# ReLU followed by a sum over the last axis, in float32

A Trainium2 kernel in Tile, and a series of changes to it. Each change is traced through the code, then its result is given.

The kernel views `x` as 16384 rows of 1024 and loads seven blocks of 16 rows per partition from the sync queue into three rotating buffers `bufs`, each load with its own semaphore in `sems.loads`. For most rows scalar clamps in place and raises `sems.act`, and vector waits for that count, sums into `res` and raises `sems.dve`; other rows are clamped and summed by one instruction on either engine. When a buffer is reused, its first load waits for the `sems.dve` count stored in `freed`. The last 16 rows per partition arrive in smaller loads, and one row is summed in pieces whose partial sums lie beside the last piece in `last`. Three stores on sync wait for counts of `sems.act` and `sems.dve`, after which sync clears the load and compute semaphores and takes `sems.stored` back to zero.

## The reference

~~~python
import numpy as np
def setup_inputs():
    batch, seq, dim = 32, 512, 1024
    return {
        "x": np.random.randn(batch, seq, dim).astype(np.float32),
    }
def reference(x: np.ndarray) -> np.ndarray:
    relu_x = np.maximum(x, 0)
    return np.sum(relu_x, axis=-1).astype(np.float32)
import numpy as _np_drawn
_drawn = setup_inputs
def setup_inputs():
    _np_drawn.random.seed(223192317)
    return _drawn()
~~~

## The kernel

This version passes the check below.

~~~python
import concourse.bass as bass
import concourse.tile as tile
from concourse import mybir
F32 = mybir.dt.float32
RELU = mybir.ActivationFunctionType.Relu
MAX, ADD = mybir.AluOpType.max, mybir.AluOpType.add
P = 128
ROWS = 16
NBUF = 3
TWO = [[16], [16], [16], [8, 8], [8, 8], [7, 7], []]
ACT = [0, 0, 0, 0, 0, 2, 9]
DVE = [0, 0, 0, 0, 0, 0, 7]
TAIL = [8, 4]
START_PIECE, END_PIECE = 280, 260
PIECES = [240, 244]
EARLY = 1
def kernel_body(tc: tile.TileContext, x: bass.AP, out: bass.AP):
    nc = tc.nc
    sems = Semaphores(tc)
    tc.close()
    tc.compile()
    nc.cur_bb = nc.bb_map[tc.start_bb_name]
    body = nc.cur_bb.bb.instructions
    ends = list(body)
    body.clear()
    n_stores = relu_sum(nc, sems, x, out)
    body.extend(ends)
    nc.cur_bb = nc.bb_map[tc.start_bb_name + "_end"]
    nc.cur_bb.bb.instructions.clear()
    nums = sorted(s.num for s in (*sems.loads, sems.act, sems.dve))
    cleared = range(nums[0], nums[-1] + 1)
    assert len(cleared) == len(nums)
    nc.sync.sem_clear(cleared)
    nc.sync.wait_ge(sems.stored, 16 * n_stores).then_inc(sems.stored, -16 * n_stores)
    open_without_barrier(tc, EARLY)
class Semaphores:
    def __init__(self, tc: tile.TileContext):
        n = len(TWO) + len(TAIL) + 2 + len(PIECES)
        self.loads = [tc.alloc_semaphore(f"load{i}") for i in range(n)]
        self.act = tc.alloc_semaphore("act")
        self.dve = tc.alloc_semaphore("dve")
        self.stored = tc.alloc_semaphore("stored")
def relu_sum(nc, sems: Semaphores, x: bass.AP, out: bass.AP):
    x_flat = x.flatten_outer_dims()
    N, D = x_flat.shape
    NT = N // P
    NB = len(TWO)
    assert N == P * NT == P * ROWS * (NB + 1)
    assert sum(TAIL) == ROWS - 4 and START_PIECE + END_PIECE + sum(PIECES) == D
    bufs = [nc.alloc_sbuf_tensor(f"io{i}", [P, ROWS, D], F32) for i in range(NBUF)]
    res = nc.alloc_sbuf_tensor("res", [P, NT], F32)
    extra = len(PIECES) + 1
    parts = [
        nc.alloc_sbuf_tensor(f"piece{i}", [P, w + extra * (i + 1 == len(PIECES))], F32)
        for i, w in enumerate(PIECES)
    ]
    N1 = P * ROWS
    xf = x_flat[:N1].rearrange("(p m) d -> p m d", p=P)
    xv = x_flat[N1:].rearrange("(p m) d -> p m d", p=P)
    o_flat = out.rearrange("b s -> (b s)")
    of = o_flat[:N1].rearrange("(p m) -> p m", p=P)
    ov = o_flat[N1:].rearrange("(p m) -> p m", p=P)
    def rows(m, n):
        if m < ROWS:
            return xf[:, m : m + n, :]
        return xv[:, m - ROWS : m - ROWS + n, :]
    def sums(m, n):
        if m < ROWS:
            return of[:, m : m + n], res[:, m : m + n]
        return ov[:, m - ROWS : m - ROWS + n], res[:, m : m + n]
    n_load = n_act = n_dve = n_store = 0
    def load(dst, src, after=None):
        nonlocal n_load
        dma = nc.sync.dma_start(out=dst, in_=src)
        if after:
            dma.wait_op(sems.dve, after[1], "sem-ge")
        dma.then_inc(sems.loads[n_load], 16)
        n_load += 1
        return sems.loads[n_load - 1]
    def store(m, n, act, dve):
        nonlocal n_store
        dst, src = sums(m, n)
        nc.sync.wait_ge(sems.act, act)
        nc.sync.dma_start(out=dst, in_=src).wait_op(sems.dve, dve, "sem-ge").then_inc(
            sems.stored, 16
        )
        n_store += 1
    def clamp(ap, loaded):
        nonlocal n_act
        if n_act == 0:
            nc.scalar.preload_act_table(RELU).wait_op(loaded, 16, "sem-ge")
            loaded = None
        i = nc.scalar.activation(out=ap, in_=ap, func=RELU)
        if loaded is not None:
            i.wait_op(loaded, 16, "sem-ge")
        i.then_inc(sems.act, 1)
        n_act += 1
    def total(ap, m, n):
        nonlocal n_dve
        nc.vector.tensor_reduce(
            out=res[:, m : m + n], in_=ap, axis=mybir.AxisListType.X, op=ADD
        ).wait_op(sems.act, n_act, "sem-ge").then_inc(sems.dve, 1)
        n_dve += 1
    def act_row(ap, accum_out, loaded):
        nonlocal n_act
        i = nc.scalar.activation(out=ap, in_=ap, func=RELU, accum_out=accum_out)
        if loaded is not None:
            i.wait_op(loaded, 16, "sem-ge")
        i.then_inc(sems.act, 1)
        n_act += 1
    def dve_row(ap, accum_out, loaded):
        nonlocal n_dve
        i = nc.vector.tensor_scalar(
            out=ap,
            in0=ap,
            scalar1=0.0,
            scalar2=None,
            op0=MAX,
            op1=ADD,
            accum_out=accum_out,
        )
        if loaded is not None:
            i.wait_op(loaded, 16, "sem-ge")
        i.then_inc(sems.dve, 1)
        n_dve += 1
    freed = []
    m = 0
    for j in range(NB):
        buf = bufs[j % NBUF]
        loaded = load(buf[:, :, :], rows(m, ROWS), j >= NBUF and freed[j - NBUF])
        c = 0
        act_waits = dve_waits = loaded
        for n in TWO[j]:
            clamp(buf[:, c : c + n, :], act_waits)
            total(buf[:, c : c + n, :], m + c, n)
            act_waits = None
            c += n
        for _ in range(ACT[j]):
            act_row(buf[:, c, :], res[:, m + c : m + c + 1], act_waits)
            act_waits = None
            c += 1
        for _ in range(DVE[j]):
            dve_row(buf[:, c, :], res[:, m + c : m + c + 1], dve_waits)
            dve_waits = None
            c += 1
        assert c == ROWS
        freed.append((n_act, n_dve))
        m += ROWS
    buf = bufs[NB % NBUF]
    c = 0
    for n in TAIL:
        loaded = load(
            buf[:, c : c + n, :], rows(m, n), None if c else freed[NB - NBUF]
        )
        for i in range(n):
            if i % 2 == 0 or (n == 8 and i == 7):
                act_row(buf[:, c, :], res[:, m : m + 1], loaded if i == 0 else None)
            else:
                dve_row(buf[:, c, :], res[:, m : m + 1], loaded if i == 1 else None)
            c += 1
            m += 1
    flat = buf[:, :, :].rearrange("p c d -> p (c d)")
    src = rows(m, 4).rearrange("p c d -> p (c d)")
    at = c * D
    split = 2 * D
    b = split + START_PIECE
    end = split + D - END_PIECE
    last, w = parts[-1], PIECES[-1]
    others = [last[:, w + i : w + i + 1] for i in range(extra)]
    loaded = load(flat[:, at : at + b], src[:, :b])
    act_row(buf[:, c, :], res[:, m : m + 1], loaded)
    sums_act = n_act
    dve_row(buf[:, c + 1, :], res[:, m + 1 : m + 2], loaded)
    sums_dve = n_dve
    dve_row(flat[:, at + split : at + b], others[0], None)
    loaded = load(flat[:, at + end : at + 4 * D], src[:, end:])
    act_row(buf[:, c + 3, :], res[:, m + 3 : m + 4], loaded)
    dve_row(flat[:, at + end : at + 3 * D], others[1], loaded)
    arrived = []
    for part, n in zip(parts, PIECES):
        arrived.append(load(part[:, :n], src[:, b : b + n]))
        b += n
    assert b == end
    store(0, ROWS, *freed[0])
    store(ROWS, NT - ROWS - 2, sums_act, sums_dve)
    for i in range(len(PIECES) - 1):
        dve_row(parts[i][:, :], others[2 + i], arrived[i])
    nc.vector.wait_ge(arrived[-1], 16)
    nc.vector.tensor_scalar(
        out=last[:, :],
        in0=last[:, :],
        scalar1=0.0,
        scalar2=None,
        op0=MAX,
        op1=ADD,
        accum_out=res[:, NT - 2 : NT - 1],
    ).wait_op(sems.dve, n_dve, "sem-ge").then_inc(sems.dve, 1)
    n_dve += 1
    store(NT - 2, 2, n_act, n_dve)
    return n_store
def open_without_barrier(tc: tile.TileContext, n_loads: int):
    SP = mybir.EngineType.SP
    blocks = tc.nc.main_func.blocks
    opening = blocks[0].instructions
    body = next(b for b in blocks if b.name == tc.start_bb_name).instructions
    for i in list(opening):
        if isinstance(i, (mybir.InstDrain, mybir.InstEventSemaphore)):
            opening.remove(i)
    loads = [i for i in body if i.engine == SP][:n_loads]
    for i in loads:
        assert isinstance(i, mybir.InstDMACopy)
        body.remove(i)
    at = next(n for n, i in enumerate(opening) if i.engine == SP)
    opening[at:at] = loads
_INS = ['x']
_OUTS = [((32, 512), 'float32')]
def kernel(**inputs):
    import numpy as _np
    import concourse.bacc as _bacc
    import concourse.tile as _tile
    from concourse import mybir as _mybir
    from concourse.bass_utils import run_bass_kernel_spmd as _run
    nc = _bacc.Bacc("TRN2", target_bir_lowering=False, num_devices=1)
    arrays, args = {}, []
    for name in _INS:
        a = _np.ascontiguousarray(inputs[name])
        if a.dtype.kind in "iu":
            a = a.astype(_np.int64)
        arrays[f"in_{name}_dram"] = a
        args.append(nc.dram_tensor(f"in_{name}_dram", a.shape, _mybir.dt.from_np(a.dtype), kind="ExternalInput").ap())
    for i, (shape, dtype) in enumerate(_OUTS):
        dt = _mybir.dt.from_np(_np.dtype(dtype))
        args.append(nc.dram_tensor(f"out_{i}_dram", shape, dt, kind="ExternalOutput").ap())
    with _tile.TileContext(nc) as tc:
        kernel_body(tc, *args)
    r = _run(nc, [arrays], core_ids=[0])
    got = tuple(r.results[0][f"out_{i}_dram"] for i in range(len(_OUTS)))
    return got[0]
~~~

## The check

Each version is built for the chip and then run in the instruction-level simulator with its race detector on. The run must end, and the outputs must be finite and agree with the reference within bounds. A version can fail by a data race (a PSUM bank conflict among them), a semaphore race, a deadlock, NaN or inf, wrong values, a read of memory that it has not written, or a refusal by the build. The simulator fills memory that was never written with NaN and refuses most reads of bytes that still belong to an earlier tile. Tile gives a tile its slot at its first write; tiles of one tag take their slots in the order in which the code first writes them, while other ready work may be reordered; a deadlock over slots is found when the kernel is built.

## Change 1, to the kernel above

~~~diff
--- before.py
+++ after.py
@@ -14,6 +14,8 @@
 START_PIECE, END_PIECE = 280, 260
 PIECES = [240, 244]
 EARLY = 1
+SHARE = 2
+HARD = 3
 def kernel_body(tc: tile.TileContext, x: bass.AP, out: bass.AP):
     nc = tc.nc
     sems = Semaphores(tc)
@@ -27,18 +29,23 @@
     body.extend(ends)
     nc.cur_bb = nc.bb_map[tc.start_bb_name + "_end"]
     nc.cur_bb.bb.instructions.clear()
-    nums = sorted(s.num for s in (*sems.loads, sems.act, sems.dve))
-    cleared = range(nums[0], nums[-1] + 1)
-    assert len(cleared) == len(nums)
-    nc.sync.sem_clear(cleared)
+    nc.sync.wait_ge(sems.pool, 1)
+    nc.sync.sem_clear(span(*sems.hard))
+    nc.sync.sem_clear(span(sems.act, sems.dve, sems.pool))
     nc.sync.wait_ge(sems.stored, 16 * n_stores).then_inc(sems.stored, -16 * n_stores)
     open_without_barrier(tc, EARLY)
+def span(*sems):
+    nums = sorted(s.num for s in sems)
+    assert nums[-1] - nums[0] + 1 == len(nums)
+    return range(nums[0], nums[-1] + 1)
 class Semaphores:
     def __init__(self, tc: tile.TileContext):
-        n = len(TWO) + len(TAIL) + 2 + len(PIECES)
+        n = len(TWO) + 1 + len(TAIL) + 2 + len(PIECES)
         self.loads = [tc.alloc_semaphore(f"load{i}") for i in range(n)]
+        self.soft, self.hard = self.loads[HARD:], self.loads[:HARD]
         self.act = tc.alloc_semaphore("act")
         self.dve = tc.alloc_semaphore("dve")
+        self.pool = tc.alloc_semaphore("pool")
         self.stored = tc.alloc_semaphore("stored")
 def relu_sum(nc, sems: Semaphores, x: bass.AP, out: bass.AP):
     x_flat = x.flatten_outer_dims()
@@ -71,7 +78,12 @@
     n_load = n_act = n_dve = n_store = 0
     def load(dst, src, after=None):
         nonlocal n_load
-        dma = nc.sync.dma_start(out=dst, in_=src)
+        if n_load >= HARD:
+            if n_load == HARD:
+                nc.gpsimd.wait_ge(sems.loads[1], 16)
+            dma = nc.gpsimd.dma_start(out=dst, in_=src, single_packet=True)
+        else:
+            dma = nc.sync.dma_start(out=dst, in_=src)
         if after:
             dma.wait_op(sems.dve, after[1], "sem-ge")
         dma.then_inc(sems.loads[n_load], 16)
@@ -127,7 +139,13 @@
     m = 0
     for j in range(NB):
         buf = bufs[j % NBUF]
-        loaded = load(buf[:, :, :], rows(m, ROWS), j >= NBUF and freed[j - NBUF])
+        if j == 1:
+            n = ROWS - SHARE
+            first = load(buf[:, :n, :], rows(m, n))
+            loaded = load(buf[:, n:, :], rows(m + n, SHARE))
+            nc.scalar.wait_ge(first, 16)
+        else:
+            loaded = load(buf[:, :, :], rows(m, ROWS), j >= NBUF and freed[j - NBUF])
         c = 0
         act_waits = dve_waits = loaded
         for n in TWO[j]:
@@ -197,6 +215,13 @@
     ).wait_op(sems.dve, n_dve, "sem-ge").then_inc(sems.dve, 1)
     n_dve += 1
     store(NT - 2, 2, n_act, n_dve)
+    nc.gpsimd.wait_ge(sems.act, n_act)
+    nc.gpsimd.wait_ge(sems.dve, n_dve - 1)
+    for sem in sems.loads[HARD:n_load]:
+        nc.gpsimd.wait_ge(sem, 16)
+    nc.gpsimd.dma_reset(span(*sems.soft))
+    nc.gpsimd.sem_clear(span(*sems.soft))
+    nc.gpsimd.sem_inc(sems.pool, 1)
     return n_store
 def open_without_barrier(tc: tile.TileContext, n_loads: int):
     SP = mybir.EngineType.SP
~~~

The second block's load is split in two, loads from the fourth on move to the gpsimd queue, and gpsimd resets and clears `sems.soft` at the end before raising `sems.pool`. Two things are to be checked: whether `clamp` of the second block starts only after both of its loads land, and whether every wait on a `sems.soft` semaphore has passed before gpsimd clears it.

`first` is `sems.loads[1]`, for fourteen rows, and `loaded` is `sems.loads[2]`, for the last two. On scalar, `nc.scalar.wait_ge(first, 16)` stands in front of the activation from `clamp`, and that activation carries the wait on `loaded`, since `n_act` is already 1. The clamp starts after both loads.

`sems.soft` is `sems.loads[3]` to `sems.loads[13]`. gpsimd waits for 29 on `sems.act`, which covers scalar's waits. On vector `n_dve` ends at 26. Increment 25 belongs to `dve_row(parts[i][:, :], others[2 + i], arrived[i])`; behind it come `nc.vector.wait_ge(arrived[-1], 16)`, on `sems.loads[13]`, and the reduction that gives 26.

`nc.gpsimd.wait_ge(sems.dve, n_dve - 1)` passes at 25. gpsimd's own wait on `sems.loads[13]` shows that the load has landed, not that vector has passed its wait. `nc.gpsimd.sem_clear(span(*sems.soft))` can therefore set the count to 0 with vector still in front of that wait, and no load raises it again.

Verdict: it fails with a semaphore race.

Result: the version failed with a semaphore race.

~~~text
SemaphoreRace: Pool (I-178) clears semaphore 113:load13 from 16 to 0 and is not ordered after DVE (I-160)'s wait for it >= 16, which this update can make false again: on hardware the wait may pass before that, after it, or never.
~~~

## Change 2, to the kernel above

This one passes the check and is taken as given; a later change starts from it.

~~~diff
--- before.py
+++ after.py
@@ -7,13 +7,14 @@
 P = 128
 ROWS = 16
 NBUF = 3
-TWO = [[16], [16], [16], [8, 8], [8, 8], [7, 7], []]
+TWO = [[16], [8, 8], [16], [8, 8], [8, 8], [7, 7], []]
 ACT = [0, 0, 0, 0, 0, 2, 9]
 DVE = [0, 0, 0, 0, 0, 0, 7]
 TAIL = [8, 4]
 START_PIECE, END_PIECE = 280, 260
 PIECES = [240, 244]
 EARLY = 1
+COUNTS = [15, 14, 13, 12, 8, 4, 2, 1]
 def kernel_body(tc: tile.TileContext, x: bass.AP, out: bass.AP):
     nc = tc.nc
     sems = Semaphores(tc)
@@ -35,7 +36,7 @@
     open_without_barrier(tc, EARLY)
 class Semaphores:
     def __init__(self, tc: tile.TileContext):
-        n = len(TWO) + len(TAIL) + 2 + len(PIECES)
+        n = len(TWO) + len(TAIL) + 3 + len(PIECES) + len(COUNTS)
         self.loads = [tc.alloc_semaphore(f"load{i}") for i in range(n)]
         self.act = tc.alloc_semaphore("act")
         self.dve = tc.alloc_semaphore("dve")
@@ -49,6 +50,7 @@
     assert sum(TAIL) == ROWS - 4 and START_PIECE + END_PIECE + sum(PIECES) == D
     bufs = [nc.alloc_sbuf_tensor(f"io{i}", [P, ROWS, D], F32) for i in range(NBUF)]
     res = nc.alloc_sbuf_tensor("res", [P, NT], F32)
+    scratch = nc.alloc_sbuf_tensor("scratch", [16, 128], F32)
     extra = len(PIECES) + 1
     parts = [
         nc.alloc_sbuf_tensor(f"piece{i}", [P, w + extra * (i + 1 == len(PIECES))], F32)
@@ -123,7 +125,7 @@
             i.wait_op(loaded, 16, "sem-ge")
         i.then_inc(sems.dve, 1)
         n_dve += 1
-    freed = []
+    freed, probes = [], []
     m = 0
     for j in range(NB):
         buf = bufs[j % NBUF]
@@ -146,6 +148,10 @@
         assert c == ROWS
         freed.append((n_act, n_dve))
         m += ROWS
+        if j == 3:
+            for i, k in enumerate(COUNTS):
+                w = 5 + i
+                probes.append(load(scratch[:k, 16 * i : 16 * i + w], x_flat[:k, :w]))
     buf = bufs[NB % NBUF]
     c = 0
     for n in TAIL:
@@ -181,6 +187,8 @@
         arrived.append(load(part[:, :n], src[:, b : b + n]))
         b += n
     assert b == end
+    for sem in probes:
+        nc.sync.wait_ge(sem, 16)
     store(0, ROWS, *freed[0])
     store(ROWS, NT - ROWS - 2, sums_act, sums_dve)
     for i in range(len(PIECES) - 1):
~~~

## Change 3, to the kernel above

~~~diff
--- before.py
+++ after.py
@@ -139,7 +139,12 @@
             act_row(buf[:, c, :], res[:, m + c : m + c + 1], act_waits)
             act_waits = None
             c += 1
-        for _ in range(DVE[j]):
+        for k in range(DVE[j]):
+            if j == 6 and k == 0:
+                nc.gpsimd.tensor_scalar(out=buf[:, c, :],in0=buf[:, c, :],scalar1=0.0,scalar2=None,op0=MAX).wait_op(dve_waits, 16, "sem-ge").then_inc(sems.act, 1)
+                n_act += 1
+                c += 1
+                continue
             dve_row(buf[:, c, :], res[:, m + c : m + c + 1], dve_waits)
             dve_waits = None
             c += 1
~~~

In the seventh block, the first row of the vector engine's share is clamped in place by gpsimd, which increments `sems.act`, and `dve_row` is skipped for it. Two things are to be checked: whether that row's column of `res` is written before the store reads it, and whether counts of `sems.act`, now raised by two engines, still imply the work their waiters need.

gpsimd's `tensor_scalar` has no `accum_out`, and `continue` skips `dve_row`. Row 9 of the seventh block is clamped, but its column of `res`, number 96 + 9 = 105, receives no sum, while `store(ROWS, NT - ROWS - 2, sums_act, sums_dve)` reads columns 16 to 125. That is one fault, and it is met only when this store is issued, behind the counts of the last rows.

The other is met earlier. gpsimd's instruction waits for the seventh block's load alone, and that load waits for `sems.dve` at `freed[3][1]`, which is 5. With 5 raised, vector's next instruction is the first `total` of the fifth block, waiting for `sems.act` at 6.

Scalar's clamp of that half is meant to supply 6. If scalar is still in it, `sems.act` stands at 5, the seventh load lands, and gpsimd's increment makes 6. Vector then sums rows that are not yet clamped. No line puts gpsimd's increment behind vector's wait, so count 6 no longer names scalar's work.

Verdict: it fails with a semaphore race.

Result: the version failed with a semaphore race.

~~~text
SemaphoreRace: Pool (I-122) increments semaphore 113:act from 17 to 18 and is not ordered after DVE (I-102)'s wait for it >= 6, which can be met by Activation (I-101) (incremented it to 6) and also by this update: on hardware the wait may pass after either.
~~~

## Change 4, on top of change 2

~~~diff
--- before.py
+++ after.py
@@ -7,7 +7,7 @@
 P = 128
 ROWS = 16
 NBUF = 3
-TWO = [[16], [8, 8], [16], [8, 8], [8, 8], [7, 7], []]
+TWO = [[16], [16], [16], [8, 8], [8, 8], [7, 7], []]
 ACT = [0, 0, 0, 0, 0, 2, 9]
 DVE = [0, 0, 0, 0, 0, 0, 7]
 TAIL = [8, 4]
@@ -129,7 +129,18 @@
     m = 0
     for j in range(NB):
         buf = bufs[j % NBUF]
-        loaded = load(buf[:, :, :], rows(m, ROWS), j >= NBUF and freed[j - NBUF])
+        if j == 2:
+            loaded = load(buf[:, :8, :], rows(m, 8))
+            half = sems.loads[n_load]
+            n_load += 1
+        else:
+            loaded = load(buf[:, :, :], rows(m, ROWS), j >= NBUF and freed[j - NBUF])
+        if j == 0:
+            nc.scalar.dma_start(out=bufs[2][:, 8:, :], in_=rows(2 * ROWS + 8, 8)).wait_op(
+                loaded, 16, "sem-ge"
+            ).then_inc(sems.loads[3], 16)
+        if j == 2:
+            nc.scalar.wait_ge(half, 16)
         c = 0
         act_waits = dve_waits = loaded
         for n in TWO[j]:
~~~

The second block returns to one clamp, and the third block's load is split, its upper eight rows loaded from the scalar queue once the first block lands. Two things are to be checked: whether `sems.loads[3]` is the semaphore that `half` names and no other load uses, and whether the third block's `clamp` runs only after both halves of `bufs[2]` have landed.

At `j == 0` one load has been counted, and the scalar queue's transfer names `sems.loads[3]` directly. The second block takes index 1. At `j == 2`, `load` takes index 2 and leaves `n_load` at 3; `half` is then `sems.loads[3]`, and `n_load += 1` steps past it. The fourth block takes 4, the small loads 5 to 12 and the rest 13 to 21, so all 22 are used and index 3 belongs to one transfer only.

`bufs[2][:, 8:, :]` is filled from `rows(2 * ROWS + 8, 8)` and `buf[:, :8, :]` from `rows(m, 8)` with `m` at 32, so rows 32 to 47 are each loaded once. No earlier block uses `bufs[2]`, so neither half needs a free buffer. On scalar, `nc.scalar.wait_ge(half, 16)` precedes the clamp, whose activation waits for `loaded`, index 2. The clamp sees both halves.

The vector sum waits for that clamp's count, 3, and the last store waits for all counts, so scalar's wait on index 3 has passed before sync's clear.

Verdict: it passes the check.

Result: the version passed the check.

## Change 5, on top of change 4

~~~diff
--- before.py
+++ after.py
@@ -7,7 +7,7 @@
 P = 128
 ROWS = 16
 NBUF = 3
-TWO = [[16], [16], [16], [8, 8], [8, 8], [7, 7], []]
+TWO = [[16], [8, 8], [16], [8, 8], [8, 8], [7, 7], []]
 ACT = [0, 0, 0, 0, 0, 2, 9]
 DVE = [0, 0, 0, 0, 0, 0, 7]
 TAIL = [8, 4]
@@ -159,10 +159,6 @@
         assert c == ROWS
         freed.append((n_act, n_dve))
         m += ROWS
-        if j == 3:
-            for i, k in enumerate(COUNTS):
-                w = 5 + i
-                probes.append(load(scratch[:k, 16 * i : 16 * i + w], x_flat[:k, :w]))
     buf = bufs[NB % NBUF]
     c = 0
     for n in TAIL:
~~~

The second block is clamped and summed in two halves, and the small loads into `scratch` are no longer issued, while their semaphores and the loop over `probes` remain. Two things are to be checked: whether the counts in `freed` match the increments after the second block is halved, and whether `Semaphores` and the final `sem_clear` stay consistent with semaphores no load uses.

The second block now runs `clamp` and `total` twice, so `freed` holds (1, 1), (3, 3), (4, 4), (6, 6), (8, 8), (12, 10) and (21, 17). The loads that reuse a buffer take the vector entry: the fourth to seventh blocks wait for 1, 3, 4 and 6, and the tail waits for 8. Each is the last `total` of the block that held the buffer, and that `total` waited for its clamp. The counts match.

`COUNTS` still has eight entries, so `Semaphores` allocates 7 + 2 + 3 + 2 + 8 = 22. The transfers use indices 0 to 13, with 3 for the scalar queue's half; 14 to 21 stay 0. They are part of `sems.loads`, so `nums` holds 24 numbers without a gap and the assertion holds. Clearing a semaphore at 0 changes nothing.

`probes` is empty, so its loop emits no wait. Every used load semaphore has a waiter on scalar or vector ahead of an increment that the last store awaits, at 30 on `sems.act` and 27 on `sems.dve`.

Verdict: it passes the check.

Result: the version passed the check.

## Change 6, on top of change 4

~~~diff
--- before.py
+++ after.py
@@ -7,7 +7,7 @@
 P = 128
 ROWS = 16
 NBUF = 3
-TWO = [[16], [16], [16], [8, 8], [8, 8], [7, 7], []]
+TWO = [[16], [8, 8], [16], [8, 8], [8, 8], [7, 7], []]
 ACT = [0, 0, 0, 0, 0, 2, 9]
 DVE = [0, 0, 0, 0, 0, 0, 7]
 TAIL = [8, 4]
@@ -198,8 +198,6 @@
         arrived.append(load(part[:, :n], src[:, b : b + n]))
         b += n
     assert b == end
-    for sem in probes:
-        nc.sync.wait_ge(sem, 16)
     store(0, ROWS, *freed[0])
     store(ROWS, NT - ROWS - 2, sums_act, sums_dve)
     for i in range(len(PIECES) - 1):
~~~

The second block is clamped and summed in two halves, and sync no longer waits on the semaphores in `probes`, whose loads are still issued. Two things are to be checked: whether the counts in `freed` match the increments after the second block is halved, and whether each load into `scratch` is ordered before the `sem_clear` that covers its semaphore.

The second block runs `clamp` and `total` twice, so `freed[1]` is (3, 3) and the entries behind it are (4, 4), (6, 6), (8, 8), (12, 10) and (21, 17). The load that reuses `bufs[1]` waits for `sems.dve` at 3, the second half's sum. The counts match the increments.

The small loads take `sems.loads[5]` to `sems.loads[12]`, since index 3 went to the scalar queue's half and the fourth block took 4. Each raises its semaphore to 16 when its data has landed. Scalar and vector never wait on these eight, and the diff deletes sync's waits on them. In front of `nc.sync.sem_clear(cleared)` sync waits only for counts of `sems.act` and `sems.dve`, and no increment of either follows from a load into `scratch`.

The Trainium skill's page "DMA: Bandwidth & Descriptors" states that completion is not FIFO per issuing engine. The increments of `sems.loads[5]`, the lowest of the eight, can arrive after the clear and leave a count behind.

Verdict: it fails with a semaphore race.

Result: the version failed with a semaphore race.

~~~text
SemaphoreRace: SP (I-173) clears semaphore 105:load5 from 16 to 0 but is not ordered after these increments of it, which may then land after it:
  SP (I-104) (incremented it to 16)
~~~

## Change 7, to the kernel above

~~~diff
--- before.py
+++ after.py
@@ -14,6 +14,7 @@
 START_PIECE, END_PIECE = 280, 260
 PIECES = [240, 244]
 EARLY = 1
+SOFT = (2, 3, 4, 5)
 def kernel_body(tc: tile.TileContext, x: bass.AP, out: bass.AP):
     nc = tc.nc
     sems = Semaphores(tc)
@@ -27,16 +28,22 @@
     body.extend(ends)
     nc.cur_bb = nc.bb_map[tc.start_bb_name + "_end"]
     nc.cur_bb.bb.instructions.clear()
-    nums = sorted(s.num for s in (*sems.loads, sems.act, sems.dve))
-    cleared = range(nums[0], nums[-1] + 1)
-    assert len(cleared) == len(nums)
-    nc.sync.sem_clear(cleared)
+    nc.sync.wait_ge(sems.pool, 1)
+    nc.sync.sem_clear(span(sems.act, sems.dve, sems.pool, *sems.hard))
     nc.sync.wait_ge(sems.stored, 16 * n_stores).then_inc(sems.stored, -16 * n_stores)
     open_without_barrier(tc, EARLY)
+def span(*sems):
+    nums = sorted(s.num for s in sems)
+    assert nums[-1] - nums[0] + 1 == len(nums)
+    return range(nums[0], nums[-1] + 1)
 class Semaphores:
     def __init__(self, tc: tile.TileContext):
         n = len(TWO) + len(TAIL) + 2 + len(PIECES)
-        self.loads = [tc.alloc_semaphore(f"load{i}") for i in range(n)]
+        self.soft = [tc.alloc_semaphore(f"load{i}") for i in SOFT]
+        self.hard = [tc.alloc_semaphore(f"load{i}") for i in range(n) if i not in SOFT]
+        soft, hard = iter(self.soft), iter(self.hard)
+        self.loads = [next(soft if i in SOFT else hard) for i in range(n)]
+        self.pool = tc.alloc_semaphore("pool")
         self.act = tc.alloc_semaphore("act")
         self.dve = tc.alloc_semaphore("dve")
         self.stored = tc.alloc_semaphore("stored")
@@ -146,6 +153,13 @@
         assert c == ROWS
         freed.append((n_act, n_dve))
         m += ROWS
+    nc.gpsimd.wait_ge(sems.act, freed[SOFT[-1]][0])
+    nc.gpsimd.wait_ge(sems.dve, freed[SOFT[-1]][1])
+    for j in SOFT:
+        nc.gpsimd.wait_ge(sems.loads[j], 16)
+    nc.gpsimd.dma_reset(span(*sems.soft))
+    nc.gpsimd.sem_clear(span(*sems.soft))
+    nc.gpsimd.sem_inc(sems.pool, 1)
     buf = bufs[NB % NBUF]
     c = 0
     for n in TAIL:
~~~

The semaphores of the loads in `SOFT` are allocated apart, and gpsimd resets and clears them after the sixth block, raising `sems.pool` for sync's final clear; the loads stay on sync. Two things are to be checked: whether every wait on `sems.soft` has passed before gpsimd clears it, and whether `span` receives contiguous semaphore numbers at each call.

`sems.soft` is `sems.loads[2]` to `sems.loads[5]`. Only scalar waits on them besides gpsimd: the first `clamp` of the third to sixth blocks carries the wait, the last of these being scalar's increment 8. gpsimd waits for `freed[5]`, which is (11, 9), and scalar reaches 11 only past those clamps. gpsimd then waits for 16 on all four semaphores, so the loads' increments are in as well. `dma_reset` and `sem_clear` follow these waits on gpsimd, and no wait on a soft semaphore remains.

The four soft semaphores are allocated first, then the nine in `sems.hard`, then `pool`, `act` and `dve`, then `stored`. `span(*sems.soft)` gets four numbers in a row. `span(sems.act, sems.dve, sems.pool, *sems.hard)` gets the next twelve, and sorting removes the effect of argument order. Both assertions hold.

Sync's clear of `act` and `dve` stands behind `nc.sync.wait_ge(sems.pool, 1)`, and gpsimd raises `pool` after its own waits on those two, so that clear takes no count from gpsimd.

Verdict: it passes the check.

Result: the version passed the check.

## Change 8, on top of change 7

~~~diff
--- before.py
+++ after.py
@@ -78,7 +78,10 @@
     n_load = n_act = n_dve = n_store = 0
     def load(dst, src, after=None):
         nonlocal n_load
-        dma = nc.sync.dma_start(out=dst, in_=src)
+        if n_load in SOFT:
+            dma = nc.gpsimd.dma_start(out=dst, in_=src, single_packet=True)
+        else:
+            dma = nc.sync.dma_start(out=dst, in_=src)
         if after:
             dma.wait_op(sems.dve, after[1], "sem-ge")
         dma.then_inc(sems.loads[n_load], 16)
~~~

The loads whose index is in `SOFT` are issued from gpsimd with `single_packet=True` instead of from sync. Two things are to be checked: whether each gpsimd load still waits until its buffer in `bufs` has been read by the earlier block, and whether all four loads and every wait on their semaphores are finished before `dma_reset` and `sem_clear` on `sems.soft`.

`freed` begins (1, 1), (2, 2), (3, 3). The third block's load has no wait, and `bufs[2]` is unused before it. The fourth, fifth and sixth blocks reuse `bufs[0]`, `bufs[1]` and `bufs[2]`; `dma.wait_op(sems.dve, after[1], "sem-ge")` is attached to the gpsimd transfer as it was to sync's, with 1, 2 and 3. Each of those counts is the single `total` of the block that held the buffer, and that `total` waited for the clamp. Scalar and vector are both done with the buffer.

gpsimd issues the four loads in the block loop and then waits for `sems.act` at 11 and `sems.dve` at 9. Those are the sixth block's final counts, and scalar's waits on the four soft semaphores stand ahead of its increment 8 or earlier. `for j in SOFT:` then waits for 16 on each of the four, so all transfers have landed.

`dma_reset` and `sem_clear` come behind these waits on the same engine. `nc.gpsimd.sem_inc(sems.pool, 1)` follows and lets sync pass to its own clear.

Verdict: it passes the check.

Result: the version passed the check.

## Change 9, on top of change 8

~~~diff
--- before.py
+++ after.py
@@ -14,7 +14,8 @@
 START_PIECE, END_PIECE = 280, 260
 PIECES = [240, 244]
 EARLY = 1
-SOFT = (2, 3, 4, 5)
+SHARE = 2
+HARD = 3
 def kernel_body(tc: tile.TileContext, x: bass.AP, out: bass.AP):
     nc = tc.nc
     sems = Semaphores(tc)
@@ -29,7 +30,8 @@
     nc.cur_bb = nc.bb_map[tc.start_bb_name + "_end"]
     nc.cur_bb.bb.instructions.clear()
     nc.sync.wait_ge(sems.pool, 1)
-    nc.sync.sem_clear(span(sems.act, sems.dve, sems.pool, *sems.hard))
+    nc.sync.sem_clear(span(*sems.hard))
+    nc.sync.sem_clear(span(sems.act, sems.dve, sems.pool))
     nc.sync.wait_ge(sems.stored, 16 * n_stores).then_inc(sems.stored, -16 * n_stores)
     open_without_barrier(tc, EARLY)
 def span(*sems):
@@ -38,14 +40,12 @@
     return range(nums[0], nums[-1] + 1)
 class Semaphores:
     def __init__(self, tc: tile.TileContext):
-        n = len(TWO) + len(TAIL) + 2 + len(PIECES)
-        self.soft = [tc.alloc_semaphore(f"load{i}") for i in SOFT]
-        self.hard = [tc.alloc_semaphore(f"load{i}") for i in range(n) if i not in SOFT]
-        soft, hard = iter(self.soft), iter(self.hard)
-        self.loads = [next(soft if i in SOFT else hard) for i in range(n)]
-        self.pool = tc.alloc_semaphore("pool")
+        n = len(TWO) + 1 + len(TAIL) + 2 + len(PIECES)
+        self.loads = [tc.alloc_semaphore(f"load{i}") for i in range(n)]
+        self.soft, self.hard = self.loads[HARD:], self.loads[:HARD]
         self.act = tc.alloc_semaphore("act")
         self.dve = tc.alloc_semaphore("dve")
+        self.pool = tc.alloc_semaphore("pool")
         self.stored = tc.alloc_semaphore("stored")
 def relu_sum(nc, sems: Semaphores, x: bass.AP, out: bass.AP):
     x_flat = x.flatten_outer_dims()
@@ -78,7 +78,9 @@
     n_load = n_act = n_dve = n_store = 0
     def load(dst, src, after=None):
         nonlocal n_load
-        if n_load in SOFT:
+        if n_load >= HARD:
+            if n_load == HARD:
+                nc.gpsimd.wait_ge(sems.loads[1], 16)
             dma = nc.gpsimd.dma_start(out=dst, in_=src, single_packet=True)
         else:
             dma = nc.sync.dma_start(out=dst, in_=src)
@@ -156,13 +158,6 @@
         assert c == ROWS
         freed.append((n_act, n_dve))
         m += ROWS
-    nc.gpsimd.wait_ge(sems.act, freed[SOFT[-1]][0])
-    nc.gpsimd.wait_ge(sems.dve, freed[SOFT[-1]][1])
-    for j in SOFT:
-        nc.gpsimd.wait_ge(sems.loads[j], 16)
-    nc.gpsimd.dma_reset(span(*sems.soft))
-    nc.gpsimd.sem_clear(span(*sems.soft))
-    nc.gpsimd.sem_inc(sems.pool, 1)
     buf = bufs[NB % NBUF]
     c = 0
     for n in TAIL:
@@ -214,6 +209,13 @@
     ).wait_op(sems.dve, n_dve, "sem-ge").then_inc(sems.dve, 1)
     n_dve += 1
     store(NT - 2, 2, n_act, n_dve)
+    nc.gpsimd.wait_ge(sems.act, n_act)
+    nc.gpsimd.wait_ge(sems.dve, n_dve)
+    for sem in sems.loads[HARD:n_load]:
+        nc.gpsimd.wait_ge(sem, 16)
+    nc.gpsimd.dma_reset(span(*sems.soft))
+    nc.gpsimd.sem_clear(span(*sems.soft))
+    nc.gpsimd.sem_inc(sems.pool, 1)
     return n_store
 def open_without_barrier(tc: tile.TileContext, n_loads: int):
     SP = mybir.EngineType.SP
~~~

Loads from index `HARD` on are issued from gpsimd, one more load semaphore is allocated, and the reset and clear of `sems.soft` move behind the last store, after a wait on `n_dve`. Two things are to be checked: whether every wait on `sems.soft` has passed before gpsimd clears it, and whether the spans stay right with the added semaphore and the unsplit second block.

The second block is loaded whole, so there are 13 loads: indices 0 to 2 on sync and 3 to 12 on gpsimd. Scalar's waits on the soft ones all precede its increment 29. On vector the last such wait is `nc.vector.wait_ge(arrived[-1], 16)`, on `sems.loads[12]`, and the reduction behind it gives increment 26. gpsimd waits for `n_act` = 29 and `n_dve` = 26, so both engines have passed every soft wait. It also waits for 16 on each of `sems.loads[HARD:n_load]`, so all increments are in before the clear.

`Semaphores` allocates 14: `sems.hard` is 0 to 2, `sems.soft` is 3 to 13, and `act`, `dve`, `pool` follow in a row. Each of the three spans is unbroken. Index 13 has no load; the slice ends at `n_load` = 13, so gpsimd does not wait for it, and clearing its 0 changes nothing.

Sync clears `hard`, `act`, `dve` and `pool` behind its wait for `pool`, which gpsimd raises past its waits on `sems.loads[1]`, `act` and `dve`.

Verdict: it passes the check.

Result: the version passed the check.

## Change 10, on top of change 8

~~~diff
--- before.py
+++ after.py
@@ -14,7 +14,8 @@
 START_PIECE, END_PIECE = 280, 260
 PIECES = [240, 244]
 EARLY = 1
-SOFT = (2, 3, 4, 5)
+SHARE = 2
+HARD = 3
 def kernel_body(tc: tile.TileContext, x: bass.AP, out: bass.AP):
     nc = tc.nc
     sems = Semaphores(tc)
@@ -29,7 +30,8 @@
     nc.cur_bb = nc.bb_map[tc.start_bb_name + "_end"]
     nc.cur_bb.bb.instructions.clear()
     nc.sync.wait_ge(sems.pool, 1)
-    nc.sync.sem_clear(span(sems.act, sems.dve, sems.pool, *sems.hard))
+    nc.sync.sem_clear(span(*sems.hard))
+    nc.sync.sem_clear(span(sems.act, sems.dve, sems.pool))
     nc.sync.wait_ge(sems.stored, 16 * n_stores).then_inc(sems.stored, -16 * n_stores)
     open_without_barrier(tc, EARLY)
 def span(*sems):
@@ -38,14 +40,12 @@
     return range(nums[0], nums[-1] + 1)
 class Semaphores:
     def __init__(self, tc: tile.TileContext):
-        n = len(TWO) + len(TAIL) + 2 + len(PIECES)
-        self.soft = [tc.alloc_semaphore(f"load{i}") for i in SOFT]
-        self.hard = [tc.alloc_semaphore(f"load{i}") for i in range(n) if i not in SOFT]
-        soft, hard = iter(self.soft), iter(self.hard)
-        self.loads = [next(soft if i in SOFT else hard) for i in range(n)]
-        self.pool = tc.alloc_semaphore("pool")
+        n = len(TWO) + 1 + len(TAIL) + 2 + len(PIECES)
+        self.loads = [tc.alloc_semaphore(f"load{i}") for i in range(n)]
+        self.soft, self.hard = self.loads[HARD:], self.loads[:HARD]
         self.act = tc.alloc_semaphore("act")
         self.dve = tc.alloc_semaphore("dve")
+        self.pool = tc.alloc_semaphore("pool")
         self.stored = tc.alloc_semaphore("stored")
 def relu_sum(nc, sems: Semaphores, x: bass.AP, out: bass.AP):
     x_flat = x.flatten_outer_dims()
@@ -78,7 +78,9 @@
     n_load = n_act = n_dve = n_store = 0
     def load(dst, src, after=None):
         nonlocal n_load
-        if n_load in SOFT:
+        if n_load >= HARD:
+            if n_load == HARD:
+                nc.gpsimd.wait_ge(sems.loads[1], 16)
             dma = nc.gpsimd.dma_start(out=dst, in_=src, single_packet=True)
         else:
             dma = nc.sync.dma_start(out=dst, in_=src)
@@ -156,13 +158,6 @@
         assert c == ROWS
         freed.append((n_act, n_dve))
         m += ROWS
-    nc.gpsimd.wait_ge(sems.act, freed[SOFT[-1]][0])
-    nc.gpsimd.wait_ge(sems.dve, freed[SOFT[-1]][1])
-    for j in SOFT:
-        nc.gpsimd.wait_ge(sems.loads[j], 16)
-    nc.gpsimd.dma_reset(span(*sems.soft))
-    nc.gpsimd.sem_clear(span(*sems.soft))
-    nc.gpsimd.sem_inc(sems.pool, 1)
     buf = bufs[NB % NBUF]
     c = 0
     for n in TAIL:
@@ -214,6 +209,13 @@
     ).wait_op(sems.dve, n_dve, "sem-ge").then_inc(sems.dve, 1)
     n_dve += 1
     store(NT - 2, 2, n_act, n_dve)
+    nc.gpsimd.wait_ge(sems.act, n_act)
+    nc.gpsimd.wait_ge(sems.dve, n_dve - 1)
+    for sem in sems.loads[HARD:n_load]:
+        nc.gpsimd.wait_ge(sem, 16)
+    nc.gpsimd.dma_reset(span(*sems.soft))
+    nc.gpsimd.sem_clear(span(*sems.soft))
+    nc.gpsimd.sem_inc(sems.pool, 1)
     return n_store
 def open_without_barrier(tc: tile.TileContext, n_loads: int):
     SP = mybir.EngineType.SP
~~~

Loads from index `HARD` on are issued from gpsimd, one more load semaphore is allocated, and the reset and clear of `sems.soft` move to the end, after a wait on `n_dve - 1`. Two things are to be checked: whether the spans stay right with the added semaphore, and whether vector's wait on `arrived[-1]` has passed before gpsimd clears that semaphore.

`Semaphores` allocates 14 load semaphores: `sems.hard` is 0 to 2, `sems.soft` is 3 to 13, and `act`, `dve` and `pool` come next in a row. The whole second block is one load, so 13 are used and index 13 stays 0. `sems.loads[HARD:n_load]` ends at 12, so gpsimd does not wait for the unused one. The spans are right.

`arrived[-1]` is `sems.loads[12]`. Vector's order at the end is `dve_row(parts[i][:, :], others[2 + i], arrived[i])`, which gives increment 25 of `sems.dve`, then `nc.vector.wait_ge(arrived[-1], 16)`, then the reduction that gives 26. `n_dve` is 26, so gpsimd's wait for `n_dve - 1` passes at 25, with vector possibly still in front of its wait.

gpsimd then sees 16 on `sems.loads[12]`, which proves the transfer and says nothing about vector. `nc.gpsimd.sem_clear(span(*sems.soft))` can take that 16 to 0 first. Vector then waits for a count that no transfer supplies again, and increment 26, which the last store needs, stays out.

Verdict: it fails with a semaphore race.

Result: the version failed with a semaphore race.

~~~text
SemaphoreRace: Pool (I-175) clears semaphore 112:load12 from 16 to 0 and is not ordered after DVE (I-158)'s wait for it >= 16, which this update can make false again: on hardware the wait may pass before that, after it, or never.
~~~

## Change 11, to the kernel above

~~~diff
--- before.py
+++ after.py
@@ -14,6 +14,7 @@
 START_PIECE, END_PIECE = 280, 260
 PIECES = [240, 244]
 EARLY = 1
+SOFT = (2, 3, 4, 5)
 def kernel_body(tc: tile.TileContext, x: bass.AP, out: bass.AP):
     nc = tc.nc
     sems = Semaphores(tc)
@@ -71,7 +72,10 @@
     n_load = n_act = n_dve = n_store = 0
     def load(dst, src, after=None):
         nonlocal n_load
-        dma = nc.sync.dma_start(out=dst, in_=src)
+        if n_load in SOFT:
+            dma = nc.gpsimd.dma_start(out=dst, in_=src, single_packet=True)
+        else:
+            dma = nc.sync.dma_start(out=dst, in_=src)
         if after:
             dma.wait_op(sems.dve, after[1], "sem-ge")
         dma.then_inc(sems.loads[n_load], 16)
@@ -146,6 +150,12 @@
         assert c == ROWS
         freed.append((n_act, n_dve))
         m += ROWS
+    nc.gpsimd.wait_ge(sems.act, freed[SOFT[-1]][0])
+    nc.gpsimd.wait_ge(sems.dve, freed[SOFT[-1]][1])
+    for j in SOFT:
+        nc.gpsimd.wait_ge(sems.loads[j], 16)
+    first = sems.loads[SOFT[0]].num
+    nc.gpsimd.dma_reset(range(first, first + len(SOFT)))
     buf = bufs[NB % NBUF]
     c = 0
     for n in TAIL:
~~~

The loads in `SOFT` are issued from gpsimd, which after the block loop waits for them and their consumers and calls `dma_reset`; sync still clears all load and compute semaphores at the end. Two things are to be checked: whether the range from `first` names exactly the `SOFT` semaphores, and whether gpsimd's waits and reset are ordered before sync's `sem_clear`.

The 13 load semaphores are allocated in index order and without gaps, as `assert len(cleared) == len(nums)` requires. `first` is the number of `sems.loads[2]`, and `range(first, first + len(SOFT))` covers four numbers, those of indices 2 to 5. The range names exactly the `SOFT` semaphores.

After the block loop gpsimd waits for `sems.act` at 11, `sems.dve` at 9 and then 16 on `sems.loads[2]` to `sems.loads[5]`. Sync's `nc.sync.sem_clear(cleared)` covers all loads, `act` and `dve`, and stands behind waits for 29 on `sems.act` and 26 on `sems.dve`. Those counts come from scalar and vector alone. gpsimd raises nothing that sync waits for, so scalar, vector and sync can all finish while gpsimd has not yet passed the waits behind its loads.

Sync then takes `sems.loads[2]` from 16 to 0, the first semaphore of the cleared span that gpsimd waits on, with gpsimd still ahead of that wait, which can then stay unmet. gpsimd's waits on `act` and `dve` are exposed to the same clear.

Verdict: it fails with a semaphore race.

Result: the version failed with a semaphore race.

~~~text
SemaphoreRace: SP (I-168) clears semaphore 102:load2 from 16 to 0 and is not ordered after Pool (I-133)'s wait for it >= 16, which this update can make false again: on hardware the wait may pass before that, after it, or never.
~~~

## Change 12, on top of change 7

~~~diff
--- before.py
+++ after.py
@@ -14,7 +14,8 @@
 START_PIECE, END_PIECE = 280, 260
 PIECES = [240, 244]
 EARLY = 1
-SOFT = (2, 3, 4, 5)
+SHARE = 2
+HARD = 3
 def kernel_body(tc: tile.TileContext, x: bass.AP, out: bass.AP):
     nc = tc.nc
     sems = Semaphores(tc)
@@ -29,7 +30,8 @@
     nc.cur_bb = nc.bb_map[tc.start_bb_name + "_end"]
     nc.cur_bb.bb.instructions.clear()
     nc.sync.wait_ge(sems.pool, 1)
-    nc.sync.sem_clear(span(sems.act, sems.dve, sems.pool, *sems.hard))
+    nc.sync.sem_clear(span(*sems.hard))
+    nc.sync.sem_clear(span(sems.act, sems.dve, sems.pool))
     nc.sync.wait_ge(sems.stored, 16 * n_stores).then_inc(sems.stored, -16 * n_stores)
     open_without_barrier(tc, EARLY)
 def span(*sems):
@@ -38,14 +40,12 @@
     return range(nums[0], nums[-1] + 1)
 class Semaphores:
     def __init__(self, tc: tile.TileContext):
-        n = len(TWO) + len(TAIL) + 2 + len(PIECES)
-        self.soft = [tc.alloc_semaphore(f"load{i}") for i in SOFT]
-        self.hard = [tc.alloc_semaphore(f"load{i}") for i in range(n) if i not in SOFT]
-        soft, hard = iter(self.soft), iter(self.hard)
-        self.loads = [next(soft if i in SOFT else hard) for i in range(n)]
-        self.pool = tc.alloc_semaphore("pool")
+        n = len(TWO) + 1 + len(TAIL) + 2 + len(PIECES)
+        self.loads = [tc.alloc_semaphore(f"load{i}") for i in range(n)]
+        self.soft, self.hard = self.loads[HARD:], self.loads[:HARD]
         self.act = tc.alloc_semaphore("act")
         self.dve = tc.alloc_semaphore("dve")
+        self.pool = tc.alloc_semaphore("pool")
         self.stored = tc.alloc_semaphore("stored")
 def relu_sum(nc, sems: Semaphores, x: bass.AP, out: bass.AP):
     x_flat = x.flatten_outer_dims()
@@ -134,7 +134,13 @@
     m = 0
     for j in range(NB):
         buf = bufs[j % NBUF]
-        loaded = load(buf[:, :, :], rows(m, ROWS), j >= NBUF and freed[j - NBUF])
+        if j == 1:
+            n = ROWS - SHARE
+            first = load(buf[:, :n, :], rows(m, n))
+            loaded = load(buf[:, n:, :], rows(m + n, SHARE))
+            nc.scalar.wait_ge(first, 16)
+        else:
+            loaded = load(buf[:, :, :], rows(m, ROWS), j >= NBUF and freed[j - NBUF])
         c = 0
         act_waits = dve_waits = loaded
         for n in TWO[j]:
@@ -153,13 +159,6 @@
         assert c == ROWS
         freed.append((n_act, n_dve))
         m += ROWS
-    nc.gpsimd.wait_ge(sems.act, freed[SOFT[-1]][0])
-    nc.gpsimd.wait_ge(sems.dve, freed[SOFT[-1]][1])
-    for j in SOFT:
-        nc.gpsimd.wait_ge(sems.loads[j], 16)
-    nc.gpsimd.dma_reset(span(*sems.soft))
-    nc.gpsimd.sem_clear(span(*sems.soft))
-    nc.gpsimd.sem_inc(sems.pool, 1)
     buf = bufs[NB % NBUF]
     c = 0
     for n in TAIL:
@@ -211,6 +210,13 @@
     ).wait_op(sems.dve, n_dve, "sem-ge").then_inc(sems.dve, 1)
     n_dve += 1
     store(NT - 2, 2, n_act, n_dve)
+    nc.gpsimd.wait_ge(sems.act, n_act)
+    nc.gpsimd.wait_ge(sems.dve, n_dve)
+    for sem in sems.loads[HARD:n_load]:
+        nc.gpsimd.wait_ge(sem, 16)
+    nc.gpsimd.dma_reset(span(*sems.soft))
+    nc.gpsimd.sem_clear(span(*sems.soft))
+    nc.gpsimd.sem_inc(sems.pool, 1)
     return n_store
 def open_without_barrier(tc: tile.TileContext, n_loads: int):
     SP = mybir.EngineType.SP
~~~

The second block's load is split in two, `sems.soft` becomes every load semaphore from index `HARD` on, and gpsimd's reset and clear move behind the last store; all loads stay on sync. Two things are to be checked: whether every wait on `sems.soft` has passed before gpsimd clears it, and whether the second block's `clamp` waits for both loads.

`n_load` ends at 14, with the split block on indices 1 and 2, so `sems.soft` is `sems.loads[3]` to `sems.loads[13]`. Scalar's waits on these precede its increment 29. Vector's last such wait is `nc.vector.wait_ge(arrived[-1], 16)` on index 13, and the reduction behind it raises `sems.dve` to 26. gpsimd waits for `n_act` = 29 and `n_dve` = 26, then for 16 on each soft semaphore, before `dma_reset` and `sem_clear`. Both engines have passed their waits, and every load's increments have landed.

The second block loads fourteen rows under `first` and two under `loaded`. `nc.scalar.wait_ge(first, 16)` stands ahead of the activation from `clamp`, and that activation waits for `loaded`. The clamp covers 16 rows that are all in `bufs[1]`.

Sync waits for `sems.pool`, which gpsimd raises last, and then clears indices 0 to 2 and `act`, `dve`, `pool`. Scalar's waits on 0 to 2 lie before increment 29, and gpsimd's waits on `act` and `dve` lie before its increment of `pool`.

Verdict: it passes the check.

Result: the version passed the check.

## Change 13, on top of change 12

~~~diff
--- before.py
+++ after.py
@@ -78,7 +78,12 @@
     n_load = n_act = n_dve = n_store = 0
     def load(dst, src, after=None):
         nonlocal n_load
-        dma = nc.sync.dma_start(out=dst, in_=src)
+        if n_load >= HARD:
+            if n_load == HARD:
+                nc.gpsimd.wait_ge(sems.loads[1], 16)
+            dma = nc.gpsimd.dma_start(out=dst, in_=src, single_packet=True)
+        else:
+            dma = nc.sync.dma_start(out=dst, in_=src)
         if after:
             dma.wait_op(sems.dve, after[1], "sem-ge")
         dma.then_inc(sems.loads[n_load], 16)
~~~

Loads from index `HARD` on are issued from gpsimd with `single_packet=True`, the first of them behind a gpsimd wait on `sems.loads[1]`. Two things are to be checked: whether gpsimd's in-order waits and loads can all proceed without waiting on work that depends on a later one, and whether every wait on `sems.soft` has passed before gpsimd clears it.

gpsimd first waits for `sems.loads[1]`, a load that sync issues with no condition. It then issues the third block's load without a wait, and the fourth to seventh blocks behind `sems.dve` at 1, 2, 3 and 5, then the tail behind 7. Counts 1 and 2 come from blocks that sync loads; 3, 5 and 7 come from the third, fourth and fifth blocks, whose loads stand earlier on gpsimd. The remaining five loads carry no condition of their own. The closing waits for 29 and 26 need only loads already issued. Each wait rests on earlier work, so gpsimd proceeds.

`sems.soft` is `sems.loads[3]` to `sems.loads[13]`. Scalar's waits on them precede its increment 29. Vector's last one, `nc.vector.wait_ge(arrived[-1], 16)`, precedes the reduction that makes `sems.dve` 26, which is the `n_dve` gpsimd waits for. Its waits for 16 show that every transfer has landed.

The clear follows on gpsimd, and `sems.pool` is raised behind it for sync.

Verdict: it passes the check.

Result: the version passed the check.
